# A change to a kernel

A Trainium2 kernel in raw Bass. Each change is traced through the code before it is run; then its result is given, and at the end why.

## The inputs

From the reference program:

~~~python
D_MODEL = 1024
BATCH = 1
SEQ = 256
DEPTH = 1
MEM_LEN = 256
MEM_HEADS = 4
MEM_HEAD_DIM = D_MODEL // MEM_HEADS
A_HEADS = 8
A_HEAD_DIM = 64
A_WIDTH = A_HEADS * A_HEAD_DIM
MOBA_BLOCK = 256
MOBA_TOPK = 3
B_HEADS = 4
B_QK_DIM = 64
B_V_DIM = 2 * B_QK_DIM
B_QK_WIDTH = B_HEADS * 2 * B_QK_DIM
B_WIDTH = B_HEADS * B_V_DIM
MIX_WIDTH = A_WIDTH + B_WIDTH
IN_WIDTH = 3 * A_WIDTH + 2 * B_QK_WIDTH + B_WIDTH
IN_SPLITS = [A_WIDTH, 2 * A_WIDTH, 3 * A_WIDTH, 3 * A_WIDTH + B_QK_WIDTH, 3 * A_WIDTH + 2 * B_QK_WIDTH]
N_ATT_HEADS = A_HEADS + B_HEADS
REL_BUCKETS = 32
REL_MAX_DIST = 128
D_FF = -(-8 * D_MODEL // (3 * 256)) * 256
Q_BLOCK = 128
EPS = 1e-6
NEG_INF = -1e30
DEPTH_2 = 2
N_A = DEPTH_2 // 2
N_B = DEPTH_2 - N_A
N_MEM = 256
HEAD_DIM = 64
RWKV_HEADS = 12
RWKV_DIM = RWKV_HEADS * HEAD_DIM
MEM_DIM = MEM_HEADS * HEAD_DIM
MIX_WIDTH_2 = RWKV_DIM + MEM_DIM
DECAY_LORA = 64
AAA_LORA = 64
MV_LORA = 32
GATE_LORA = 128
A_IN = RWKV_IN + MEM_DIM
MLA_HEADS = 12
def setup_inputs(seed=0):
    out = dict(first_inputs(seed))
    for name, value in second_inputs(seed + 1).items():
        if name != "x":
            out[name + "_2"] = value
    return out
def setup_inputs(seed=0):
    import zlib
    import numpy as np
    out = dict(_drawn_inputs(seed))
    spreads = {}
    factors = {'moba_out_g': 3.377,
     'diff_subln_g': 3.821,
     'cross_norm_g': 8.0,
     'mem_norm_g': 8.0,
     'ffn_norm_g': 3.448,
     'mem_norm_g_2': 8.0,
     'a_norm1_g_2': 2.951,
     'a_aaa_bias_2': 3.092,
     'a_lnx_g_2': 6.161,
     'a_lnx_b_2': 4.619,
     'a_norm2_g_2': 3.496,
     'kv_norm_g_2': 8.0,
     'kv_latent_g_2': 8.0,
     'b_norm1_g_2': 8.0,
     'b_q_norm_g_2': 8.0,
     'b_norm2_g_2': 4.796,
     'final_norm_g_2': 2.857}
    for name, (base, spread) in spreads.items():
        noise = np.random.default_rng([zlib.crc32(name.encode()), seed]).standard_normal(out[name].shape)
        drawn = base * np.exp(spread * noise) if base else spread * noise
        out[name] = __import__('jax').numpy.asarray(drawn.astype(out[name].dtype))
    for name, factor in factors.items():
        out[name] = (out[name] * factor).astype(out[name].dtype)
    return out
~~~

## The kernel

This version passes the check below. Parts that the changes do not touch are left out, as marked.

~~~python
import math
import numpy as np
import concourse.bass as bass
from concourse import mybir
F32 = mybir.dt.float32
F32R = mybir.dt.float32r
I32 = mybir.dt.int32
ACT = mybir.ActivationFunctionType
ALU = mybir.AluOpType
AX = mybir.AxisListType
P = 128
S = 256
NT = S // P
D = 1024
KT = D // P
# ... lines 16 to 21 left out
RING = 4
UNIT = 2048
AHEAD = 3
A_HEADS, B_HEADS, MEM_HEADS, RW_HEADS, MLA_HEADS = 8, 4, 4, 12, 12
# ... lines 26 to 38 left out
        self.first, self.count, at = {}, stages, 0
        for stage, n in stages.items():
            self.first[stage] = at
            at += n
    def at(self, stage, n):
        assert 0 <= n < self.count[stage], (stage, n)
        return self.sem, self.step * (self.first[stage] + n + 1)
    def all(self, stage):
        return self.at(stage, self.count[stage] - 1)
# ... lines 48 to 50 left out
    def at(self, chain, n):
        return self.chains[chain].at("all", n)
    def all(self, chain):
        return self.chains[chain].all("all")
# ... lines 55 to 58 left out
        self.engine, self.sem, self.n = engine, nc.alloc_semaphore(name), 0
# ... lines 60 to 98 left out
    units, of = [], {}
    for name, job in JOBS.items():
        of[name] = []
# ... lines 102 to 133 left out
TURNS = {"mix": FULL, "mem": FULL, "mixed": FULL, "mem2": FULL, "oc": FULL, "lat": [(0, 0, 2), (1, 0, 2)],
         "qlat": [(0, 0, 4), (1, 0, 4)], "bmix": FULL}
SPLITS = {"cross": 1, "ffn0": 1, "n1": 1, "ffn1": 1, "kvb": 2, "ffn2": 1}
class Kernel:
    def __init__(self, nc, t, out_dram, total_units):
        self.nc, self.t, self.out_dram = nc, t, out_dram
        self.units, self.of = schedule()
# ... lines 141 to 148 left out
        turns = {n: len(g) for n, g in TURNS.items()}
        self.loaded = [nc.alloc_semaphore(f"weights_loaded_{s}") for s in range(RING)]
        self.hi_done = nc.alloc_semaphore("weights_hi")
        self.lo_done = nc.alloc_semaphore("weights_lo")
        self.used = nc.alloc_semaphore("weights_used")
        self.io_x = nc.alloc_semaphore("x_loaded")
        self.io_mem = [nc.alloc_semaphore(f"mem_loaded_{n}") for n in range(2)]
# ... lines 156 to 170 left out
        self.squares = Signal(nc, "squares_summed", mix=2, mem=2, moba=2, sub=8, mem2=2, lat=2, qlat=2)
        self.rstd_done = Signal(nc, "inverse_rms", **norms)
        self.normed = Signal(nc, "rows_normed", moba=2, sub=8, lat=2, qlat=2)
# ... lines 174 to 190 left out
        self.turned = Signal(nc, "blocks_turned", **turns)
        self.ch_hi = Signal(nc, "channels_hi", **turns)
        self.ch_lo = Signal(nc, "channels_lo", **turns)
        self.x_gained = Signal(nc, "channels_gained", mix=4, mem=4, mem2=4)
# ... lines 195 to 235 left out
        both = 2 * LEVELS
# ... lines 237 to 267 left out
    def work(self, name, kb, shape, dtype=F32):
        size = 4 * int(np.prod(shape[1:]))
        assert kb * KB + size <= self.arena_size, (name, kb * KB + size, self.arena_size)
        return self.nc.alloc_sbuf_tensor_at(name, shape, dtype, offset=int(self.arena + kb * KB))
    def memory(self):
# ... lines 273 to 275 left out
        self.w_raw = nc.alloc_sbuf_tensor_at("w_raw", [P, RING, UNIT], F32, offset=ring_at)
        self.w_lo = nc.alloc_sbuf_tensor_at("w_lo", [P, RING, UNIT], F32R, offset=ring_at)
        self.w_hi = self.sb("w_hi", [P, RING, UNIT], F32R)
        self.x, self.xn = self.sb("x", [P, KT, S]), self.sb("xn", [P, NT, D])
        at = nc.sbuf_base + (-nc.sbuf_base) % 64
# ... lines 281 to 292 left out
        self.cols = self.sb("cols", [P, 64])
# ... lines 294 to 299 left out
        self.lnx_eps, self.unit = self.sb("lnx_eps", [P, 1]), self.sb("unit", [P, C])
# ... lines 301 to 306 left out
        work = self.work
# ... lines 308 to 311 left out
        self.bank = [nc.alloc_psum_tensor(f"bank{b}", [P, 512], F32)[:, :] for b in range(8)]
# ... lines 313 to 325 left out
        self.MG = work("mem_channels_gained", 32, [P, KT, S])
# ... lines 327 to 332 left out
        self.mem2, self.mem2_squares = work("mem2_rows", 56, [P, NT, D]), work("mem2_squares", 44, [P, NT, D])
# ... lines 334 to 340 left out
        self.gates, self.values = work("gates", 54, [P, 2, 2, S]), work("values", 58, [P, 2, 2, S])
# ... lines 342 to 362 left out
        self.rhs, self.state = work("rhs", 44, [P, 2, RWB, C]), work("state", 80, [P, NC, RWB, C])
# ... lines 364 to 367 left out
        self.KH, self.KL = work("kv_channels_hi", 8, [P, KT, S], F32R), work("kv_channels_lo", 16, [P, KT, S], F32R)
        self.ckr, self.bproj = work("latent_rows", 24, [P, NT, 288]), work("b_proj", 27, [P, NT, 768])
        self.causal = work("causal", 0, [P, 384])
        self.LH, self.LL = work("latent_hi", 33, [P, 2, S], F32R), work("latent_lo", 35, [P, 2, S], F32R)
# ... lines 372 to 377 stand in the diff
        _, _, c0, width, _ = JOBS[name]
        if name in ("ck0", "ck1"):
            return self.proj[:, tok, c0:c0 + width]
        dst = {"in": self.proj, "cv": self.cross_v, "cq": self.cq, "kv": self.kv, "bi": self.bproj,
               "bq": self.qr}[name[:2]]
        return (self.ckr if name == "kvd" else dst)[:, tok, c0:c0 + width]
    def turn_source(self, stage, tok, k):
        src = {"mem": self.mem1, "mem2": self.mem2}.get(stage, self.xn)
        return src[:, tok, k * P:(k + 1) * P]
    def turn_target(self, stage):
# ... lines 388 to 394 stand in the diff
    def split_gain(self, stage, part, b):
        if stage == "n1":
            return self.gn1[:, b:b + 1]
        return self.gain_cols(("kv", "b1")[part] if stage == "kvb" else stage, b)
# ... lines 399 to 401 left out
        if stage in ROW_NORMS:
# ... lines 403 to 411 left out
    def attention(self, tag):
        n, step, bias = ATTENTIONS[tag]
        spans = (P, S) if bias else (S, S)
        dv = {"b": P, "c": 256}.get(tag, 64)
        return n, step, spans, (0, spans[0]), sum(spans), dv
# ... lines 417 to 437 left out
        at, w = {"a": (0, 64), "b": (512, P), "c": (0, 256), "l": (0, 64)}.get(tag, (RW, 64))
# ... lines 439 to 450 left out
        if stage in ("qk_a", "qk_b"):
# ... lines 452 to 465 left out
def recurrence_order():
# ... lines 467 to 484 stand in the diff
def removal_side(c):
# ... lines 486 to 488 left out
def tensor_program(k):
    nc, PE, bank, ident = k.nc, k.nc.tensor, k.bank, k.ident[:, :]
    def matmul(out, lhs, rhs, start, stop):
        return nc.tensor.matmul(out, lhs, rhs, start=start, stop=stop)
    def warm(n, b):
        for _ in range(n):
            nc.tensor.transpose(bank[b][:, 0:P], ident, ident)
    def turns(stage, groups, *after):
        for sem, value in after:
# ... lines 498 to 505 stand in the diff
            t.then_inc(k.turned.sem, 1)
    known = set()
    def turned_ready(stage, tok, kk, low):
        n = next(n for n, g in enumerate(TURNS[stage]) if g[0] == tok and g[1] <= kk < g[1] + g[2])
        if (stage, n, low) not in known:
            known.add((stage, n, low))
            PE.wait_ge(*(k.ch_lo if low else k.ch_hi).at(stage, n))
    def split_ready(stage, part, kk, low):
        if (stage, part, kk, low) not in known:
# ... lines 515 to 517 left out
    def product(name, i, x, turned=None, split=None):
# ... lines 519 to 540 left out
        for p_, (low, w) in enumerate(((0, k.w_hi), (1, k.w_hi), (0, k.w_lo))):
# ... lines 542 to 549 left out
    def job(name, x, turned=None, split=None):
        for i in range(len(k.of[name])):
            product(name, i, x, turned, split)
    def channel_block(out, u, cols, k0, n, pitch, x, start, stop, turned=None, split=None):
        s = u % RING
        for p_, (low, w) in enumerate(PASSES):
# ... lines 556 to 564 left out
    def channel_product(name, i, x, turned=None, split=None):
# ... lines 566 to 575 left out
    def channel_job(name, x, turned=None, split=None):
        for i in range(len(k.of[name])):
            channel_product(name, i, x, turned, split)
    def mean_squares(stage):
        PE.wait_ge(*k.sums.all(stage))
        for j in range(2 if stage == "n1" else 1):
            for tok in range(NT):
                c = 2 * j + tok
                m = matmul(bank[7][:, c:c + 1], k.R[:, j, tok * P:(tok + 1) * P], k.mean_col[:, 0:1], True, True)
        m.then_inc(k.ms.sem, 1)
    def broadcast(stage):
        PE.wait_ge(*k.diag.all(stage))
        for j in range(4 if stage == "n1" else 2):
            m = matmul(bank[7][:, j * P:(j + 1) * P], k.ones[:, :], k.diag_at[:, j, :], True, True)
        m.then_inc(k.r_made.sem, 1)
    def kept(name):
        PE.wait_ge(*k.rows_v.all(name))
        if name in k.rows_a.count:
            PE.wait_ge(*k.rows_a.all(name))
    def heads_turned(stage, blocks, banks=(4, 5, 6, 7), freed=()):
# ... lines 596 to 604 left out
    def attention(tag, between=None, after=0):
# ... lines 606 to 641 left out
    def one_unit(names, x, freed, turned_of=None):
        state = {"n": 0}
        flat = [(name, i) for name in names for i in range(len(k.of[name]))]
        def go():
            if state["n"] == len(flat):
                return
            name, i = flat[state["n"]]
            state["n"] += 1
            if i == 0:
                at = names.index(name)
                if at or freed:
                    kept(names[at - 1] if at else freed)
            product(name, i, x[name], (turned_of or {}).get(name))
        return go
    X, M, L, Q = (k.XH, k.XL), (k.MH, k.ML), (k.LH, k.LL), (k.QH, k.QL)
    PE.wait_ge(*k.pool_once.at("ident", 0))
    warm(18, 4)
    PE.wait_ge(k.io_mix, 16)
# ... lines 660 to 665 stand in the diff
        b = bank[2 + h % 6]
        if h == 1:
            PE.wait_ge(*k.dve_once.at("mixcols", 0))
        if 2 <= h < 6:
            PE.wait_ge(*k.x_gained.at("mix", h - 2))
            PE.wait_ge(*k.x_kept.at("mix", h - 2))
        if h >= 6:
# ... lines 673 to 679 stand in the diff
    kept("in0")
    job("in2", X)
    kept("in1")
# ... lines 683 to 689 left out
    beside = ["in3", "in4", "in5", "ck0", "ck1", "cv0", "cv1"]
    unit = one_unit(beside, {n: X if n[0] == "i" else M for n in beside}, "in2", {"ck0": "mem"})
    def beside_a(i):
        if i == 1:
# ... lines 694 to 696 left out
            nc.tensor.transpose(bank[3][:, 0:ROWS_LOADED], k.vector_rows[0:ROWS_LOADED, :], k.ident[0:ROWS_LOADED, 0:ROWS_LOADED])
# ... lines 698 to 719 stand in the diff
    turns("mixed", (0, 1), k.normed.all("moba"))
    turns("mixed", (2, 3), k.normed.all("sub"))
    channel_job("out0", k.OC["mixed"], "mixed")
    turns("mem2", (0, 1, 2, 3), (k.io_mem[1], 16))
    PE.wait_ge(*k.o.all("b"))
    channel_job("out1", k.OC["mixed"])
    PE.wait_ge(*k.x_gained.all("mem2"))
    heads_turned("ck", column_blocks(k.proj, 0, 8))
    PE.wait_ge(*k.added.at("cross", 1))
# ... lines 729 to 746 stand in the diff
    kept("kv_m0")
    kept("kv_m1")
    for n in range(2):
        PE.wait_ge(*k.ch_hi.at("oc", n))
        PE.wait_ge(*k.ch_lo.at("oc", n))
# ... lines 752 to 757 left out
    def feed_forward(n):
        name, stage = f"ff{n}", f"ffn{n}"
# ... lines 760 to 770 left out
        def way_back(pair):
# ... lines 772 to 774 left out
            for m_ in range(KT):
                for p_, (low, w) in enumerate(PASSES):
                    if m_ == 0 and low:
                        PE.wait_ge(*k.hid_lo.at(name, pair))
# ... lines 779 to 782 left out
                if pair == NPAIR - 1 and m_ in (1, 3, 5):
                    m.then_inc(k.blocks.sem, 1)
            m.then_inc(k.used, 1)
        for pair in range(NPAIR):
# ... lines 787 to 794 stand in the diff
                way_back(pair - 1)
# ... lines 796 to 798 left out
    for g in range(6):
        if g >= 2:
            PE.wait_ge(*k.raw_made.at("ain", 2 * (g - 2) + 1))
        for i in range(len(k.of[f"ain{g}"])):
# ... lines 803 to 809 stand in the diff
        s, x = u % RING, k.OC["amix"]
        PE.wait_ge(k.lo_done, u + 1)
        for m_ in tiles:
            for p_, (low, w) in enumerate(PASSES):
                if ready is not None and m_ == 0 and p_ != 1:
                    PE.wait_ge(*(k.o_lo if low else k.o_hi).at("chunk", ready))
# ... lines 816 to 825 left out
        way_part(name, 1, range(4), (0, 1, 2, 3), False, True, None if g else NC).then_inc(k.used, 1)
# ... lines 827 to 862 stand in the diff
    kept("bq2")
# ... lines 864 to 873 stand in the diff
# ... lines 874 to 877 left out
    PE.wait_ge(*k.added.at("last", 0))
    for b in range(KT):
        PE.wait_ge(*k.ch_squares.at("last", b))
# ... lines 881 to 891 left out
    nc, PE, bank, ident = k.nc, k.nc.tensor, k.bank, k.ident[:, :]
# ... lines 893 to 960 left out
    for piece, n, level in recurrence_order():
# ... lines 962 to 985 left out
        elif piece in ("values", "rhs"):
# ... lines 987 to 1076 left out
def vector_program(k):
    nc, V, bank = k.nc, k.nc.vector, k.bank
    split = {"n": 0, "end": k.of["aout0"][0][0]}
    def lo(n):
        while split["n"] < min(n, split["end"]):
            u = split["n"]
            s = u % RING
# ... lines 1084 to 1089 stand in the diff
            V.wait_ge(*k.rstd_done.at(stage, tok))
            V.scalar_tensor_tensor(out=k.xn[:, tok, 0:width], in0=rows[:, tok, 0:width], scalar=k.rstd_cols(stage)[:, tok:tok + 1],
                                   in1=k.gain_of({"qlat": "q"}.get(stage, stage)), op0=ALU.mult,
                                   op1=ALU.mult).then_inc(k.normed.sem, 1)
    def channels_lo(stage, turns):
        hi, low = k.turn_target(stage)
        for n in turns:
            tok, k0, m = TURNS[stage][n]
            cols = (slice(None), slice(k0, k0 + m), slice(tok * P, (tok + 1) * P))
            V.wait_ge(*k.ch_hi.at(stage, n))
            V.tensor_tensor(low[cols], bank[k.turn_bank(stage, n)][:, 0:m * P].rearrange("p (k t) -> p k t", k=m),
                            hi[cols].bitcast(F32), ALU.subtract).then_inc(k.ch_lo.sem, 1)
    def gained(stage, n, rows):
        tok, k0, m = TURNS[stage][n]
        V.wait_ge(*k.turned.at(stage, n))
        V.tensor_tensor(rows[:, k0:k0 + m, tok * P:(tok + 1) * P],
                        bank[k.turn_bank(stage, n)][:, 0:m * P].rearrange("p (k t) -> p k t", k=m),
                        k.gain_cols(stage)[:, k0:k0 + m].unsqueeze(2).to_broadcast((P, m, P)), ALU.mult).then_inc(k.x_gained.sem, 1)
    def gained_lo(stage, n, rows):
        hi, low = k.turn_target(stage)
        tok, k0, m = TURNS[stage][n]
        cols = (slice(None), slice(k0, k0 + m), slice(tok * P, (tok + 1) * P))
        V.wait_ge(*k.ch_hi.at(stage, n))
        V.tensor_tensor(low[cols], rows[cols], hi[cols].bitcast(F32), ALU.subtract).then_inc(k.ch_lo.sem, 1)
    def gained_split(stage, rows):
        for n in range(len(TURNS[stage])):
            gained(stage, n, rows)
            gained_lo(stage, n, rows)
    def product(name, i):
        u = k.of[name][i][0]
        lo(u + 1)
        lo(u + AHEAD)
    def rows_of(name):
        _, _, _, width, banks = JOBS[name]
        norm = k.job_norm(name)
        V.wait_ge(*k.tok0.at(name, 0))
        if norm is not None:
            V.wait_ge(*k.rstd_done.at(norm, 0))
        for c in range(0, width, 512):
            w = min(512, width - c)
            rows, made = k.job_rows(name, 0)[:, c:c + w], bank[banks[c // 512]][:, 0:w]
            if norm is None:
                V.tensor_copy(rows, made).then_inc(k.rows_v.sem, 1)
            else:
                V.tensor_scalar(rows, made, k.rstd_cols(norm)[:, 0:1], None, ALU.mult).then_inc(k.rows_v.sem, 1)
    def job(name):
        for i in range(len(k.of[name])):
            product(name, i)
        rows_of(name)
    def split_lo(stage, part, b):
        hi, low = k.split_target(stage, part)
        V.wait_ge(*k.x_hi.at(stage, KT * part + b))
        V.scalar_tensor_tensor(out=low[:, b, :], in0=k.x[:, b, :], scalar=k.split_gain(stage, part, b), in1=hi[:, b, :].bitcast(F32),
                               op0=ALU.mult, op1=ALU.subtract).then_inc(k.x_lo.sem, 1)
# ... lines 1144 to 1148 left out
        stage = RESIDUAL[name]
# ... lines 1150 to 1162 left out
    def sum_blocks(stage, j=0):
        V.wait_ge(*k.ch_squares.at(stage, 9 if j else 1))
        V.tensor_reduce(out=k.R[:, j, :], in_=k.sq[stage + "_2" * j][:, :, :].rearrange("p k t -> p t k"), axis=AX.X,
                        op=ALU.add).then_inc(k.sums.sem, 1)
    def mean_squares(stage):
        n = 4 if stage == "n1" else 2
        V.wait_ge(*k.ms.all(stage))
        V.tensor_copy(k.ch_ms[:, CH_NORMS.index(stage), 0:n], bank[4 if stage == "last" else 7][:, 0:n]).then_inc(k.ms_kept.sem, 1)
    def heads_copied(stage, n, dst, rows=P):
        V.wait_ge(*k.ht_turned.at(stage, n))
        V.tensor_copy(dst, bank[k.heads_bank(stage, n)][0:rows, :].rearrange("p (k t) -> p k t", k=2)).then_inc(k.ht_v.sem, 1)
    def attention(tag, between=None, finish=None):
# ... lines 1175 to 1202 left out
        for i in range(n + 2 + (finish is not None)):
            if i < n:
                for h in range(i * step, (i + 1) * step):
# ... lines 1206 to 1218 left out
                    else:
                        L = b[:, 0:total]
# ... lines 1221 to 1245 left out
    def one_unit(names, rows):
        flat, state = [(name, i) for name in names for i in range(len(k.of[name]))], {"n": 0}
        def go():
            if state["n"] == len(flat):
                return
            name, i = flat[state["n"]]
            state["n"] += 1
            product(name, i)
            if i == len(k.of[name]) - 1:
                rows(name)
        return go
# ... lines 1257 to 1262 left out
    for n in range(2):
        gained_lo("mix", n, k.XG)
    lo(1)
    for n in range(2, 4):
# ... lines 1267 to 1278 stand in the diff
    V.tensor_tensor(k.lprod[:, :, :], lv[:, :, 0, :], lv[:, :, 1, :], ALU.mult).then_inc(k.dve_once.sem, 1)
    V.wait_ge(*k.dve_once.at("lam", 0))
    V.tensor_reduce(out=k.lamb[:, 0:2], in_=k.lprod[:, :, :], axis=AX.X, op=ALU.add).then_inc(k.dve_once.sem, 1)
# ... lines 1282 to 1288 left out
    unit = one_unit(["in3", "in4", "in5", "ck0", "ck1", "cv0", "cv1"], rows_of)
    def beside_a(i):
        if i == 1:
# ... lines 1292 to 1295 left out
            V.wait_ge(*k.pe_once.at("cols", 0))
            n = KT * len(CHANNEL_GAINS)
            V.tensor_copy(k.cols[:, 0:ROWS_LOADED], bank[3][:, 0:ROWS_LOADED]).then_inc(k.dve_once.sem, 1)
# ... lines 1299 to 1315 stand in the diff
            rows = k.xn[:, tok, 512 + P * i:640 + P * i]
            V.wait_ge(*k.rstd_done.at("sub", 2 * i + tok))
            V.scalar_tensor_tensor(out=rows, in0=rows, scalar=k.rstd2[:, 2 * i + tok:2 * i + tok + 1], in1=k.gain_of("sub"),
                                   op0=ALU.mult, op1=ALU.mult).then_inc(k.normed.sem, 1)
# ... lines 1320 to 1322 left out
    gained_split("mem2", k.MG)
    residual_job("out1", 4)
    sum_blocks("cross")
# ... lines 1326 to 1333 stand in the diff
    heads_copied("cq", 3, k.cqT[:, 6:8, :])
# ... lines 1335 to 1338 left out
            V.tensor_scalar(k.mem_v[n][:, tok, :], bank[tok][:, 256:512], k.rstd_cols("mem2")[:, tok:tok + 1], None,
                            ALU.mult).then_inc(k.rows_v.sem, 1)
    unit = one_unit(["kv_m0", "kv_m1"], memory_values)
# ... lines 1342 to 1346 left out
    def feed_forward(n):
        name, stage = f"ff{n}", f"ffn{n}"
        R = k.R[:, 0:1, :].to_broadcast((P, 2, S))
        def pairs(b):
            return bank[b][:, :].rearrange("p (k t) -> p k t", k=2)
# ... lines 1352 to 1360 stand in the diff
            else:
                V.wait_ge(*k.hid_lo.at(name, pair - 1))
            V.tensor_tensor(k.gates[:, par, :, :], pairs(2 * par), R, ALU.mult).then_inc(k.gate_scaled.sem, 1)
            V.wait_ge(k.used, u + 2)
            V.tensor_tensor(k.values[:, par, :, :], pairs(2 * par + 1), R, ALU.mult).then_inc(k.up_scaled.sem, 1)
            if pair:
                lo(u + 2 + AHEAD)
            V.wait_ge(*k.silu.at(name, pair))
            V.wait_ge(*k.up_scaled.at(name, pair))
            V.tensor_tensor(k.values[:, par, :, :], k.gates[:, par, :, :], k.values[:, par, :, :], ALU.mult).then_inc(k.hidden.sem, 1)
            V.wait_ge(*k.hid_hi.at(name, pair))
            V.tensor_tensor(k.HL[:, par, :, :], k.values[:, par, :, :], k.HH[:, par, :, :].bitcast(F32),
                            ALU.subtract).then_inc(k.hid_lo.sem, 1)
# ... lines 1374 to 1379 left out
    for g in range(6):
# ... lines 1381 to 1387 stand in the diff
            raw_channels(k, 0, R2)
# ... lines 1389 to 1393 left out
        for b in range(2 * (g - 2), 2 * (g - 1)) if g >= 2 else ():
# ... lines 1395 to 1401 stand in the diff
    V.wait_ge(*k.dve.so_far())
# ... lines 1403 to 1412 left out
        k.dve.mark(V.scalar_tensor_tensor(out=red, in0=around, scalar=-part, in1=src, op0=ALU.mult, op1=ALU.add))
# ... lines 1414 to 1424 left out
    sum_blocks("kvb")
# ... lines 1426 to 1439 stand in the diff
            if tok:
# ... lines 1441 to 1447 left out
            k.dve.mark(V.tensor_tensor(t1, k.tmp[:, 0, 0:heads, :], k.tmp[:, 1, 0:heads, :], ALU.subtract))
            V.tensor_tensor(t2, k.tmp[:, 2, 0:heads, :], k.tmp[:, 3, 0:heads, :], ALU.add).then_inc(k.dve_once.sem, 1)
# ... lines 1450 to 1456 stand in the diff
    V.wait_ge(*k.rows_a.all("bq2"))
    V.wait_ge(*k.rows_v.all("bq2"))
# ... lines 1459 to 1473 left out
        V.tensor_scalar(k.xn[:, 0, 512 * half:512 * half + 512], bank[half][:, :], k.rstd_cols("last")[:, 0:1], None,
                        ALU.mult).then_inc(k.last_rows_v.sem, 1)
def raw_channels(k, g, R):
    V, name = k.nc.vector, f"ain{g}"
    for n, b0 in enumerate(range(4 * g, min(4 * g + 4, 22), 2)):
# ... lines 1479 to 1489 left out
        k.dve.mark(V.tensor_tensor(k.sh[:, b0:b0 + 2, :], k.raw[:, b0:b0 + 2, 0:S], k.raw[:, b0:b0 + 2, 1:S + 1], ALU.subtract))
        V.wait_ge(*k.dve.so_far())
# ... lines 1492 to 1498 stand in the diff
    def columns(name):
        return k.cols[:, COL_OF[name]:COL_OF[name] + RWB]
# ... lines 1501 to 1505 left out
        V.tensor_tensor_scan(out=cs[:, b, :, :].rearrange("p c t -> p (c t)"), data0=k.reset[:, :, :].rearrange("p c t -> p (c t)"),
                             data1=k.sig[:, b, :, :].rearrange("p c t -> p (c t)"), initial=0.0, op0=ALU.mult,
                             op1=ALU.add).then_inc(k.dve_once.sem, 1)
# ... lines 1509 to 1521 left out
        V.scalar_tensor_tensor(out=o, in0=o, scalar=-1.0, in1=bank[1 + n][:, :], op0=ALU.mult, op1=ALU.mult).then_inc(k.dve_once.sem, 1)
# ... lines 1523 to 1537 left out
        k.dve.mark(V.scalar_tensor_tensor(out=additions(half), in0=of_chunks(lr, half), scalar=-1.0, in1=decays(k.up, half, 1),
                                          op0=ALU.mult, op1=ALU.mult))
# ... lines 1540 to 1608 left out
    for piece, n, level in recurrence_order():
# ... lines 1610 to 1639 left out
        elif piece == "state":
# ... lines 1641 to 1648 stand in the diff
            V.wait_ge(*k.m_hi.all("one"))
            low, hi = k.OC["amix"][1][:, RWB:KT, :], k.OC["amix"][0][:, RWB:KT, :]
            V.tensor_tensor(low, bank[7][:, :].rearrange("p (k t) -> p k t", k=2), hi.bitcast(F32), ALU.subtract).then_inc(k.m_lo.sem, 1)
        elif piece == "y":
# ... lines 1653 to 1674 left out
    V, made = k.nc.vector, k.bank[5][removal_side(n), 0:RWB * C].rearrange("p (b v) -> p b v", b=RWB)
# ... lines 1676 to 1683 left out
def scalar_program(k):
    nc, A, bank = k.nc, k.nc.scalar, k.bank
    split = {"n": 0, "end": k.of["aout0"][0][0]}
    def hi(n):
        while split["n"] < min(n, split["end"]):
            u = split["n"]
            s = u % RING
            A.wait_ge(k.loaded[s], 16 * (u // RING + 1))
            if u >= RING:
                A.wait_ge(k.used, u - RING + 1)
            A.activation(k.w_hi[:, s, :], k.w_raw[:, s, :], ACT.Copy).then_inc(k.hi_done, 1)
            split["n"] += 1
    def squares(stage, rows, width, junk=None):
        for tok in range(NT):
            A.activation((k.xn if junk is None else junk)[:, tok, 0:width], rows[:, tok, 0:width], ACT.Square,
                         scale=float(width) ** -0.5, accum_out=k.rstd_cols(stage)[:, tok:tok + 1]).then_inc(k.squares.sem, 1)
    def channels_hi(stage, turns):
        high, _ = k.turn_target(stage)
        for n in turns:
            tok, k0, m = TURNS[stage][n]
            A.wait_ge(*k.turned.at(stage, n))
            A.activation(high[:, k0:k0 + m, tok * P:(tok + 1) * P],
                         bank[k.turn_bank(stage, n)][:, 0:m * P].rearrange("p (k t) -> p k t", k=m),
                         ACT.Copy).then_inc(k.ch_hi.sem, 1)
    def gained_hi(stage, gained, groups=(0, 1, 2, 3)):
        high, _ = k.turn_target(stage)
        for n in groups:
            tok, k0, m = TURNS[stage][n]
            cols = (slice(None), slice(k0, k0 + m), slice(tok * P, (tok + 1) * P))
            A.wait_ge(*k.x_gained.at(stage, n))
            A.activation(high[cols], gained[cols], ACT.Copy).then_inc(k.ch_hi.sem, 1)
    def product(name, i):
        u = k.of[name][i][0]
        hi(u + 1)
        hi(u + AHEAD)
    def rows_of(name):
        _, _, _, width, banks = JOBS[name]
        per, norm = -(-width // 512), k.job_norm(name)
        A.wait_ge(k.used, k.of[name][-1][0] + 1)
        if norm is not None:
            A.wait_ge(*k.rstd_done.all(norm))
        for c in range(0, width, 512):
            w = min(512, width - c)
            A.activation(k.job_rows(name, 1)[:, c:c + w], bank[banks[per + c // 512]][:, 0:w], ACT.Copy,
                         scale=1.0 if norm is None else k.rstd_cols(norm)[:, 1:2]).then_inc(k.rows_a.sem, 1)
    def job(name):
        for i in range(len(k.of[name])):
            product(name, i)
        rows_of(name)
    def split_hi(stage, part, b):
        high, _ = k.split_target(stage, part)
# ... lines 1735 to 1746 left out
    def broadcast(stage):
        n = 2 if stage == "n1" else 1
        A.wait_ge(*k.r_made.all(stage))
        A.activation(k.R[:, 0:n, :], bank[7][:, 0:n * S].rearrange("p (k t) -> p k t", k=n), ACT.Copy).then_inc(k.r_kept.sem, 1)
    def heads_copied(stage, n, dst, rows=P):
        A.wait_ge(*k.ht_turned.at(stage, n))
        A.activation(dst, bank[k.heads_bank(stage, n)][0:rows, :].rearrange("p (k t) -> p k t", k=2), ACT.Copy).then_inc(k.ht_a.sem, 1)
    def attention(tag, between=None, finish=None):
        n, step, spans, off, total, dv = k.attention(tag)
        bias = ATTENTIONS[tag][2]
        for i in range(n + 2 + (finish is not None)):
            if i < n:
                for h in range(i * step, (i + 1) * step):
                    L = k.lbuf[:, h % 2, 0:total] if bias else bank[4 + h % 2][:, 0:total]
# ... lines 1761 to 1787 left out
    def one_unit(names, rows):
        flat, state = [(name, i) for name in names for i in range(len(k.of[name]))], {"n": 0}
        def go():
            if state["n"] == len(flat):
                return
            name, i = flat[state["n"]]
            state["n"] += 1
            product(name, i)
            if i == len(k.of[name]) - 1:
                rows(name)
        return go
# ... lines 1799 to 1801 left out
    nc.scalar.dma_start(k.hot[:, :], k.t["bucket_one_hot"]).then_inc(k.io_table, 16)
# ... lines 1803 to 1808 stand in the diff
    for n, (tok, k0, m) in enumerate(TURNS["mix"]):
        A.activation(k.x[:, k0:k0 + m, tok * P:(tok + 1) * P], bank[4 + n][:, :].rearrange("p (k t) -> p k t", k=m),
                     ACT.Copy).then_inc(k.x_kept.sem, 1)
# ... lines 1812 to 1822 stand in the diff
        skew = bass.AP(k.toep.tensor, P - 1 + at, [[RL - 1, P], [P * RL, NH], [1, n]])
        nc.scalar.dma_start(k.bias[:, :, tile * P:tile * P + n], skew).then_inc(k.io_bias, 16)
    product("in1", 1)
    rows_of("in1")
# ... lines 1827 to 1831 left out
    unit = one_unit(["in3", "in4", "in5", "ck0", "ck1", "cv0", "cv1"], rows_of)
    def beside_a(i):
        if i == 2:
            A.wait_ge(k.io_mem[0], 16)
            A.wait_ge(*k.dve_once.all("masks"))
# ... lines 1837 to 1854 stand in the diff
            at = slice(512 + P * i, 640 + P * i)
            A.activation(k.mem_squares[:, tok, at], k.xn[:, tok, at], ACT.Square, scale=float(P) ** -0.5,
                         accum_out=k.rstd2[:, 2 * i + tok:2 * i + tok + 1]).then_inc(k.squares.sem, 1)
# ... lines 1858 to 1860 left out
    A.wait_ge(k.io_mem[1], 16)
# ... lines 1862 to 1870 left out
    def memory_keys(name):
        n = int(name[-1])
        A.wait_ge(*k.rstd_done.all("mem2"))
        for tok in range(NT):
            A.wait_ge(*(k.tok0.at(name, 0) if tok == 0 else (k.used, k.of[name][-1][0] + 1)))
            A.activation(k.mk_rows[n][:, tok, :], bank[tok][:, 0:256], ACT.Copy,
                         scale=k.rstd_cols("mem2")[:, tok:tok + 1]).then_inc(k.rows_a.sem, 1)
    unit = one_unit(["kv_m0", "kv_m1"], memory_keys)
# ... lines 1879 to 1919 left out
# ... lines 1920 to 1938 stand in the diff
# ... lines 1939 to 1957 left out
    for half in range(2):
        A.wait_ge(*k.last_turned.at("last", half))
        A.activation(k.xn[:, 1, 512 * half:512 * half + 512], bank[2 + half][:, :], ACT.Copy,
                     scale=k.rstd_cols("last")[:, 1:2]).then_inc(k.last_rows_a.sem, 1)
def recurrence_scalar(k, attention, hi):
# ... lines 1963 to 2005 left out
    for piece, n, level in recurrence_order():
# ... lines 2007 to 2016 left out
        elif piece == "u":
            for q in range(2 if n < 2 else 1):
# ... lines 2019 to 2025 stand in the diff
            if n >= 2:
                A.wait_ge(*k.o_v.at("chunk", n - 2))
            A.activation(k.ysq[n % 2], bank[Y_BANK[n]][:, 0:RWB * C], ACT.Square, scale=0.125).then_inc(k.sq_a.sem, 1)
# ... lines 2029 to 2273 left out
~~~

## The check

Each version is built for the chip and then run in the instruction-level simulator with its race detector on. The run must end, and the outputs must be finite and agree with the reference within bounds. A version can fail by a data race, a semaphore race, a deadlock, NaN or inf, wrong values, a read of memory that it has not written, or a refusal by the build. The simulator fills memory that was never written with NaN and refuses most reads of bytes that still belong to an earlier tile. The race detector takes semaphore waits and drains, with what follows from them, as order. Queue order serves between TensorE's matmuls and transposes, except in the row-tile case below; on another engine it does not order a compute instruction's write after an earlier compute instruction's read, whatever the distance. It also counts as data races, when nothing orders them, two engines on one PSUM bank and 32-partition quadrant, reads included; two matmuls from different row tiles of one tiling mode into one bank and quadrant; and two Pool instructions in which different Q7 cores both read or both write the same 16 partitions, the cores being counted from each operand's start partition. A wait on an engine's compute instruction covers its earlier compute instructions. Most reads of SBUF or PSUM bytes last written under another tensor's name are refused, padding included.

## Change 1, to the kernel above

~~~diff
--- before.py
+++ after.py
@@ -372,6 +372,7 @@
         self.QH, self.QL = work("q_latent_hi", 37, [P, 4, S], F32R), work("q_latent_lo", 41, [P, 4, S], F32R)
         self.kv, self.qr = work("kv", 8, [P, NT, 2 * RW]), work("q", 45, [P, NT, MLA_HEADS * QK])
         self.tmp, self.kcat = work("rotate", 56.5, [P, 4, MLA_HEADS, 16]), work("k_cat", 60, [P, NT, MLA_HEADS * QK])
+        self.q_squares = work("q_squares", 60, [P, NT, 512])
         self.qmT1 = work("memory_queries_1", 54.5, [P, 2, S])
         self.q96, self.k96 = work("q_channels", 20, [QK, MLA_HEADS, S]), work("k_channels", 69.5, [QK, MLA_HEADS, S])
     def job_rows(self, name, tok):
@@ -388,7 +389,7 @@
         return {"mix": (self.XH, self.XL), "mem": (self.MH, self.ML), "mem2": (self.MH, self.ML), "lat": (self.LH, self.LL),
                 "qlat": (self.QH, self.QL)}.get(stage) or self.OC[stage]
     def turn_bank(self, stage, n):
-        return (0, 1)[n % 2] if stage == "mem" else 4 + n
+        return (6, 7, 0, 1)[n] if stage == "mem" else 4 + n
     def gain_cols(self, name, b=None):
         c0 = CHANNEL_GAINS[name][0]
         return self.gcols[:, c0:c0 + KT] if b is None else self.gcols[:, c0 + b:c0 + b + 1]
@@ -467,18 +468,19 @@
     order = []
     for level in range(1, LEVELS + 1):
         order += [("first", 0, level), ("first", 1, level)]
+        order += [("high", level - 1, 0)] if level <= 4 else []
         order += [("keys", level - 2, 0)] if 2 <= level < NC + 1 else [("batch", 2, 0)] if level == 1 else []
         order += [("second", 0, level), ("second", 1, level)]
         order += [("batch", 3, 0)] if level == 1 else [("rest", level - 2, 0)] if level < 4 else []
-    beside = [[("rhs", 0)], [("u", 0)], [("state", 0), ("unit", 0)], [("values", 1), ("rhs", 1)], [("u", 1), ("unit", 1)],
-              [("before", 0), ("y", 0)], [("state", 1), ("variance", 0)], [("before", 1), ("y", 1), ("unit", 2)],
-              [("values", 2), ("rhs", 2)], [("variance", 1), ("unit", 3)]]
+    beside = [[("rhs", 0), ("low", 0)], [("u", 0), ("low", 1)], [("state", 0), ("low", 2)], [("values", 1), ("rhs", 1), ("low", 3)],
+              [("u", 1), ("low", 4)], [("before", 0), ("y", 0), ("low", 5)], [("state", 1), ("variance", 0), ("low", 6)],
+              [("before", 1), ("y", 1), ("low", 7)], [("values", 2), ("rhs", 2)], [("variance", 1), ("low", 8)]]
     for level in range(1, LEVELS + 1):
         order += [("first", 2, level), ("first", 3, level)] + [(piece, n, 0) for piece, n in beside.pop(0)]
         order += [("second", 2, level), ("second", 3, level)] + [(piece, n, 0) for piece, n in beside.pop(0)]
     order += [(piece, n, 0) for piece, n in (
-        ("u", 2), ("memory", 0), ("state", 2), ("scale", 0), ("values", 3), ("rhs", 3), ("before", 2), ("scale", 1), ("u", 3), ("y", 2),
-        ("before", 3), ("y", 3), ("variance", 2), ("way", 0), ("variance", 3), ("way", 1), ("scale", 2), ("scale", 3))]
+        ("u", 2), ("memory", 0), ("low", 9), ("state", 2), ("scale", 0), ("low", 10), ("values", 3), ("rhs", 3), ("low", 11), ("before", 2),
+        ("scale", 1), ("u", 3), ("low", 12), ("low", 13), ("y", 2), ("before", 3), ("low", 14), ("low", 15), ("y", 3), ("variance", 2), ("way", 0), ("variance", 3), ("way", 1), ("scale", 2), ("scale", 3))]
     return order
 def key_side(c):
     return slice(C * (c % 2), C * (c % 2) + C)
@@ -498,8 +500,6 @@
             PE.wait_ge(sem, value)
         for n in groups:
             tok, k0, m = TURNS[stage][n]
-            if stage == "mem" and n >= 2:
-                PE.wait_ge(*k.x_gained.at("mem", n - 2))
             b = bank[k.turn_bank(stage, n)]
             for j in range(m):
                 t = nc.tensor.transpose(b[:, j * P:(j + 1) * P], k.turn_source(stage, tok, k0 + j), ident)
@@ -660,6 +660,7 @@
     nc.tensor.transpose(bank[3][:, 0:KT], k.gain_rows[0:KT, :], k.ident[0:KT, 0:KT]).then_inc(k.pe_once.sem, 1)
     turns("mix", (0, 1, 2, 3), (k.io_x, 16))
     first_product(X)
+    product("in0", 1, X, "mix")
     PE.wait_ge(*k.act_once.all("table"))
     PE.wait_ge(*k.dve_once.at("table", 0))
     for h in range(NH):
@@ -673,7 +674,6 @@
             PE.wait_ge(*(k.line_a if h % 2 else k.line_v).at("heads", (h - 6) // 2))
         matmul(b[:, 0:RL], k.tab_hi[:, h:h + 1].to_broadcast((NB, P)), k.hot_r[:, :], True, False)
         matmul(b[:, 0:RL], k.tab_lo[:, h:h + 1].to_broadcast((NB, P)), k.hot_r[:, :], False, True).then_inc(k.bias_made.sem, 1)
-    product("in0", 1, X, "mix")
     PE.wait_ge(*k.line_v.at("heads", 3))
     PE.wait_ge(*k.line_a.at("heads", 3))
     job("in1", X)
@@ -698,22 +698,28 @@
             nc.tensor.transpose(bank[3][:, P:P + n], k.gain_rows[0:n, :], k.ident[0:n, 0:n]).then_inc(k.pe_once.sem, 1)
         if i == 2:
             PE.wait_ge(*k.dve_once.at("cols", 1))
-        if i == 4:
-            kept("in4")
-            turns("mem", (0, 1, 2, 3), (k.io_mem[0], 16))
-            PE.wait_ge(*k.x_gained.all("mem"))
-        if i < A_HEADS:
+        if i < 6:
             unit()
     attention("a", beside_a)
     PE.wait_ge(*k.rows_v.all("in5"))
     PE.wait_ge(*k.rows_a.all("in5"))
     PE.wait_ge(*k.pt.all("a"))
     heads_turned("qk_b", column_blocks(k.proj, 1536, 4), (4, 5), ([k.biased.at("a", 6)], [k.biased.at("a", 7)]))
+    turns("mem", (0, 1, 2, 3), (k.io_mem[0], 16))
     heads_turned("qk_b", column_blocks(k.proj, 2048, 4), (4, 5), ([k.ht_a.at("qk_b", 0)], [k.ht_v.at("qk_b", 0)]))
     PE.wait_ge(*k.ht_a.all("qk_b"))
     PE.wait_ge(*k.ht_v.all("qk_b"))
     PE.wait_ge(*k.o.all("a"))
-    attention("b", lambda i: unit())
+    for n in range(2, 4):
+        PE.wait_ge(*k.ch_hi.at("mem", n))
+        PE.wait_ge(*k.ch_lo.at("mem", n))
+    for n in range(2):
+        PE.wait_ge(*k.x_gained.at("mem", n))
+    def beside_b(i):
+        unit()
+        if i in (1, 3):
+            unit()
+    attention("b", beside_b)
     PE.wait_ge(*k.biased.all("b"))
     PE.wait_ge(*k.pt.all("b"))
     kept("cv1")
@@ -729,18 +735,18 @@
     product("cq0", 0, X, split=("cross", 0))
     PE.wait_ge(*k.ht_a.all("ck"))
     PE.wait_ge(*k.ht_v.all("ck"))
+    product("cq0", 1, X, split=("cross", 0))
     mean_squares("cross")
-    product("cq0", 1, X, split=("cross", 0))
     PE.wait_ge(*k.added.at("cross", 3))
     job("cq1", X)
-    kept("cq0")
+    unit = one_unit(["kv_m0", "kv_m1"], {"kv_m0": M, "kv_m1": M}, "cq0", {"kv_m0": "mem2"})
+    unit()
     kept("cq1")
     PE.wait_ge(*k.ms_kept.all("cross"))
     heads_turned("cq", column_blocks(k.cq, 0, 8))
     PE.wait_ge(*k.ht_a.all("cq"))
     PE.wait_ge(*k.ht_v.all("cq"))
-    unit = one_unit(["kv_m0", "kv_m1"], {"kv_m0": M, "kv_m1": M}, None, {"kv_m0": "mem2"})
-    attention("c", lambda i: unit())
+    attention("c", lambda i: unit() if i else None)
     PE.wait_ge(*k.exped.all("c"))
     PE.wait_ge(*k.pt.all("c"))
     turns("oc", (0, 1, 2, 3), k.o.all("c"))
@@ -787,8 +793,10 @@
             PE.wait_ge(*(k.added.at(stage, 2 * pair + 1) if pair < 2 else k.up_scaled.at(name, pair - 2)))
             for i in range(2):
                 gates_and_values(pair, i)
-                if pair == 0:
-                    (broadcast if i else mean_squares)(stage)
+                if (pair, i) == (0, 1):
+                    mean_squares(stage)
+                if (pair, i) == (1, 0):
+                    broadcast(stage)
             if pair == 1:
                 PE.wait_ge(*k.r_kept.all(stage))
             if pair:
@@ -803,7 +811,7 @@
             channel_product(f"ain{g}", i, X, split=("n1", 0))
             if (g, i) == (0, 1):
                 mean_squares("n1")
-            if (g, i) == (1, 0):
+            if (g, i) == (1, 1):
                 broadcast("n1")
     def way_part(name, i, tiles, kks, start, final=False, ready=None):
         u, k0, _ = k.of[name][i]
@@ -827,36 +835,36 @@
     feed_forward(1)
     PE.wait_ge(*k.up_scaled.all("ff1"))
     product("kvd", 0, (k.KH, k.KL), split=("kvb", 0))
+    product("kvd", 1, (k.KH, k.KL), split=("kvb", 0))
     mean_squares("kvb")
-    product("kvd", 1, (k.KH, k.KL), split=("kvb", 0))
     job("bin0", X, split=("kvb", 1))
-    warm(18, 4)
-    turns("lat", (0, 1), k.normed.all("lat"))
     kept("kvd")
     job("bin1", X)
-    PE.wait_ge(*k.ch_lo.all("lat"))
-    warm(18, 4)
-    turns("qlat", (0, 1), k.normed.all("qlat"))
+    turns("lat", (0, 1), k.normed.all("lat"))
+    kept("bin0")
     kept("bin1")
-    PE.wait_ge(*k.ch_lo.all("qlat"))
     PE.wait_ge(*k.ms_kept.all("kvb"))
     heads_turned("m1", column_blocks(k.bproj, 512, 2), (6,))
+    product("kvu0", 0, L, "lat")
+    turns("qlat", (0, 1), k.normed.all("qlat"))
     PE.wait_ge(*k.ht_a.all("m1"))
-    kept("bin0")
+    PE.wait_ge(*k.ch_lo.all("qlat"))
     ups = ["kvu0", "kvu1", "bq0", "bq1", "bq2"]
     def beside_m1(i):
-        if i < len(ups):
-            if i:
-                kept(ups[i - 1])
-            product(ups[i], 0, L if ups[i][0] == "k" else Q, "lat" if ups[i][0] == "k" else "qlat")
+        if 1 <= i + 1 < len(ups):
+            kept(ups[i])
+            product(ups[i + 1], 0, L if ups[i + 1][0] == "k" else Q, "lat" if ups[i + 1][0] == "k" else "qlat")
     attention("m1", beside_m1)
     PE.wait_ge(*k.exped.all("m1"))
     PE.wait_ge(*k.pt.all("m1"))
+    warm(8, 2)
     PE.wait_ge(*k.act_once.all("kcat"))
     PE.wait_ge(*k.pool_once.all("k_rot"))
     def head_blocks(src):
         return [(src[:, tok, QK * h:QK * (h + 1)], QK) for h in range(MLA_HEADS) for tok in range(NT)]
     heads_turned("l", head_blocks(k.kcat), (4, 5, 6, 7), [[], [], [], [], [k.ht_v.at("l", 0)], [k.ht_a.at("l", 0)]])
+    PE.wait_ge(*k.o.all("m1"))
+    warm(10, 2)
     PE.wait_ge(*k.dve_once.all("q_turned"))
     kept("bq0")
     kept("bq1")
@@ -864,10 +872,10 @@
     heads_turned("l", head_blocks(k.qr), (4, 5, 6, 7),
                  [[k.ht_v.at("l", 2)], [k.ht_a.at("l", 2)], [k.ht_v.at("l", 1)], [k.ht_a.at("l", 1)],
                   [k.ht_v.at("l", 3)], [k.ht_a.at("l", 3)]])
+    warm(6, 2)
     PE.wait_ge(*k.ht_v.all("l"))
     PE.wait_ge(*k.ht_a.all("l"))
-    PE.wait_ge(*k.o.all("m1"))
-    attention("l")
+    attention("l", lambda i: warm(8, 0) if i == 0 else None)
     PE.wait_ge(*k.biased.all("l"))
     PE.wait_ge(*k.pt.all("l"))
     turns("bmix", (0, 1, 2, 3), k.o.all("l"), k.o.all("m1"))
@@ -1084,6 +1092,14 @@
             V.wait_ge(k.hi_done, u + 1)
             V.tensor_tensor(k.w_lo[:, s, :], k.w_raw[:, s, :], k.w_hi[:, s, :].bitcast(F32), ALU.subtract).then_inc(k.lo_done, 1)
             split["n"] += 1
+    def low_part(u, n):
+        s, cols = u % RING, slice(n * UNIT // 4, (n + 1) * UNIT // 4)
+        assert split["n"] == u
+        V.wait_ge(k.hi_done, u + 1)
+        low = V.tensor_tensor(k.w_lo[:, s, cols], k.w_raw[:, s, cols], k.w_hi[:, s, cols].bitcast(F32), ALU.subtract)
+        if n == 3:
+            low.then_inc(k.lo_done, 1)
+            split["n"] += 1
     def norm_rows(stage, rows, width):
         V.wait_ge(*k.gain_loaded({"qlat": "q"}.get(stage, stage)))
         for tok in range(NT):
@@ -1267,12 +1283,14 @@
         gained_lo("mix", n, k.XG)
     V.wait_ge(*k.act_once.at("table", 0))
     V.tensor_tensor(k.tab_lo[:, :], k.tab[:, :], k.tab_hi[:, :].bitcast(F32), ALU.subtract).then_inc(k.dve_once.sem, 1)
-    product("in0", 0)
+    lo(k.of["in0"][1][0] + 1)
+    rows_of("in0")
     for h in range(0, NH, 2):
         V.wait_ge(*k.bias_made.at("heads", h))
         V.tensor_copy(k.line[:, h, :], bank[2 + h % 6][:, 0:RL]).then_inc(k.line_v.sem, 1)
-    product("in0", 1)
-    rows_of("in0")
+        if h == 4:
+            lo(k.of["in1"][0][0] + 1)
+    lo(k.of["in0"][1][0] + AHEAD)
     job("in1")
     V.wait_ge(*k.gain_loaded("lambda"))
     lv = k.gain_of("lambda").rearrange("p (a b d) -> p a b d", a=2, b=2)
@@ -1299,17 +1317,23 @@
             V.tensor_copy(k.gcols[:, KT:n], bank[3][:, P + KT:P + n]).then_inc(k.dve_once.sem, 1)
             V.wait_ge(*k.dve_once.at("cols", 1))
             V.tensor_tensor(k.gn1[:, :], k.gain_cols("n1"), k.gain_cols("final"), ALU.mult).then_inc(k.dve_once.sem, 1)
-        if i == 4:
-            gained_split("mem", k.MG)
-        if i < A_HEADS:
+        if i < 6:
             unit()
     attention("a", beside_a)
     heads_copied("qk_b", 1, k.qT[:, 2:4, :])
+    gained("mem", 0, k.MG)
+    gained("mem", 1, k.MG)
     heads_copied("qk_b", 3, k.kT[:, 2:4, :])
+    gained("mem", 2, k.MG)
+    gained("mem", 3, k.MG)
+    for n in range(4):
+        gained_lo("mem", n, k.MG)
     def beside_b(i):
         if i == 0:
             norm_rows("moba", k.xn, 512)
         unit()
+        if i in (1, 3):
+            unit()
     def head_norm(i):
         V.wait_ge(*k.gain_loaded("sub"))
         for tok in range(NT):
@@ -1326,8 +1350,8 @@
     heads_copied("ck", 1, k.cross_kT[:, 2:4, :])
     heads_copied("ck", 3, k.cross_kT[:, 6:8, :])
     product("cq0", 0)
+    product("cq0", 1)
     mean_squares("cross")
-    product("cq0", 1)
     rows_of("cq0")
     job("cq1")
     heads_copied("cq", 1, k.cqT[:, 2:4, :])
@@ -1352,9 +1376,9 @@
         for pair in range(NPAIR):
             par, u = pair % 2, k.of[name][2 * pair][0]
             lo(u + AHEAD)
+            lo(u + 1 + AHEAD)
             if pair == 0:
                 mean_squares(stage)
-            lo(u + 1 + AHEAD)
             V.wait_ge(*k.gate_made.at(name, pair))
             if pair == 0:
                 V.wait_ge(*k.r_kept.all(stage))
@@ -1381,7 +1405,7 @@
         name = f"ain{g}"
         for i in range(len(k.of[name])):
             product(name, i)
-            if (g, i) == (1, 0):
+            if (g, i) == (0, 1):
                 mean_squares("n1")
         if g == 1:
             V.wait_ge(*k.r_kept.all("n1"))
@@ -1395,7 +1419,7 @@
             V.scalar_tensor_tensor(out=k.x[:, b, :], in0=k.x[:, b, :], scalar=k.gain_cols("final", b), in1=k.R[:, 0, :], op0=ALU.mult,
                                    op1=ALU.mult).then_inc(k.x1.sem, 1)
     split["end"] = k.total_units
-    recurrence_vector(k, attention, lo)
+    recurrence_vector(k, attention, low_part)
     rope, red = k.rope, k.rope[:, 2, :, :]
     angle, around = rope[:, 0, :, :], rope[:, 1, :, :]
     k.dve.mark(V.tensor_copy(k.posf[:, :], k.posi[:, :]))
@@ -1426,14 +1450,17 @@
     for b in range(KT):
         split_lo("kvb", 1, b)
     product("kvd", 0)
+    product("kvd", 1)
     mean_squares("kvb")
-    product("kvd", 1)
     rows_of("kvd")
-    job("bin0")
+    product("bin0", 0)
+    product("bin0", 1)
     norm_rows("lat", k.ckr, 256)
+    rows_of("bin0")
+    job("bin1")
     channels_lo("lat", (0, 1))
-    job("bin1")
     norm_rows("qlat", k.bproj, 512)
+    job("kvu0")
     channels_lo("qlat", (0, 1))
     def rotate(src, heads, stage):
         for tok in range(NT):
@@ -1450,7 +1477,7 @@
     V.wait_ge(*k.rows_a.all("kvd"))
     V.wait_ge(*k.act_once.at("cos", 0))
     rotate(k.ckr[:, :, 256:288].unsqueeze(2), 1, "k_turned")
-    last = ["kvu0", "kvu1", "bq0", "bq1", "bq2"]
+    last = ["kvu1", "bq0", "bq1", "bq2"]
     attention("m1", lambda i: job(last[i]) if i < len(last) else None)
     V.wait_ge(*k.rows_a.all("bq0"))
     V.wait_ge(*k.rows_a.all("bq1"))
@@ -1492,7 +1519,7 @@
         for b in (b0, b0 + 1):
             V.scalar_tensor_tensor(out=k.sh[:, b, :], in0=k.sh[:, b, :], scalar=k.col("a_shift_mu_2", b),
                                    in1=k.raw[:, b, 1:S + 1], op0=ALU.mult, op1=ALU.add).then_inc(k.dve_once.sem, 1)
-def recurrence_vector(k, attention, lo):
+def recurrence_vector(k, attention, low_part):
     nc, V, bank, sh = k.nc, k.nc.vector, k.bank, k.sh
     rB, kB = sh[:, 0:RWB, :], sh[:, RWB:2 * RWB, :]
     kk, lr, cs, ar = k.kk, k.lr, k.cs, k.ar
@@ -1641,8 +1668,8 @@
             V.wait_ge(*k.st_p.at("chunk", n))
             V.tensor_tensor(k.state[:, n + 1, :, :], bank[6][:, 0:RWB * C].rearrange("p (b v) -> p b v", b=RWB),
                             k.state_factor[:, :, n:n + 1].to_broadcast((P, RWB, C)), ALU.mult).then_inc(k.st_v.sem, 1)
-        elif piece == "unit":
-            lo(k.of["aout0"][0][0] + n + 1)
+        elif piece == "low":
+            low_part(k.of["aout0"][0][0] + n // 4, n % 4)
         elif piece in ("rhs", "u") and n >= 2:
             kept_by_dve(k, piece, n)
         elif piece == "memory":
@@ -1803,6 +1830,7 @@
     gained_hi("mix", k.XG, (0, 1))
     hi(1)
     gained_hi("mix", k.XG, (2, 3))
+    hi(2)
     A.wait_ge(k.io_table, 32)
     A.activation(k.tab_hi[:, :], k.tab[:, :], ACT.Copy).then_inc(k.act_once.sem, 1)
     A.activation(k.hot_r[:, :], k.hot[:, :], ACT.Copy).then_inc(k.act_once.sem, 1)
@@ -1812,11 +1840,11 @@
     A.wait_ge(k.io_x, 16)
     squares("mix", k.xn, D, k.mem_squares)
     product("in0", 0)
+    rows_of("in0")
     for h in range(1, NH, 2):
         A.wait_ge(*k.bias_made.at("heads", h))
         A.activation(k.line[:, h, :], bank[2 + h % 6][:, 0:RL], ACT.Copy).then_inc(k.line_a.sem, 1)
     product("in0", 1)
-    rows_of("in0")
     product("in1", 0)
     A.wait_ge(k.io_lines, 16 * NH // 4)
     for tile, (at, n) in enumerate(((P, P), (0, S))):
@@ -1837,18 +1865,19 @@
             A.wait_ge(*k.dve_once.at("cols", 0))
             A.wait_ge(*k.dve_once.all("lam"))
             squares("mem", k.mem1, D, k.mem_squares)
-        if i == 4:
-            gained_hi("mem", k.MG)
-        if i < A_HEADS:
+        if i < 6:
             unit()
     attention("a", beside_a)
     heads_copied("qk_b", 0, k.qT[:, 0:2, :])
     heads_copied("qk_b", 2, k.kT[:, 0:2, :])
+    gained_hi("mem", k.MG)
     def beside_b(i):
         if i == 0:
             A.wait_ge(*k.o.all("a"))
             squares("moba", k.xn, 512, k.mem_squares)
         unit()
+        if i in (1, 3):
+            unit()
     def head_norm(i):
         A.wait_ge(*k.o.at("b", i))
         for tok in range(NT):
@@ -1920,19 +1949,21 @@
     for b in range(KT):
         split_hi("kvb", 1, b)
     job("kvd")
-    job("bin0")
+    product("bin0", 0)
     A.wait_ge(*k.rows_v.all("kvd"))
     A.wait_ge(*k.rows_a.all("kvd"))
-    squares("lat", k.ckr, 256)
-    channels_hi("lat", (0, 1))
-    job("bin1")
+    product("bin0", 1)
+    squares("lat", k.ckr, 256, k.q_squares)
+    rows_of("bin0")
     A.wait_ge(*k.rows_v.all("bin0"))
     A.wait_ge(*k.rows_a.all("bin0"))
-    A.wait_ge(*k.turned.all("lat"))
-    squares("qlat", k.bproj, 512)
+    squares("qlat", k.bproj, 512, k.q_squares)
+    job("bin1")
+    channels_hi("lat", (0, 1))
+    heads_copied("m1", 0, k.qmT1[:, :, :])
+    job("kvu0")
     channels_hi("qlat", (0, 1))
-    heads_copied("m1", 0, k.qmT1[:, :, :])
-    last = ["kvu0", "kvu1", "bq0", "bq1", "bq2"]
+    last = ["kvu1", "bq0", "bq1", "bq2"]
     attention("m1", lambda i: job(last[i]) if i < len(last) else None)
     kcat = k.kcat[:, :, :].rearrange("p t (h d) -> p t h d", d=QK)
     for name in ("kvu0", "kvu1"):
@@ -2019,7 +2050,7 @@
                 A.wait_ge(*k.u_p.at(f"q{q}", n))
                 A.activation(solutions(k, n, q), bank[4 + q][removal_side(n), 0:RWB * C].rearrange("p (b v) -> p b v", b=RWB),
                              ACT.Copy).then_inc(k.u_a.of(f"q{q}"), 1)
-        elif piece == "unit":
+        elif piece == "high":
             hi(k.of["aout0"][0][0] + n + 1)
         elif piece == "y":
             A.wait_ge(*k.y_p.at("chunk", n))
~~~

### Trace

1. Hunks in order.
- `q_squares`: 4 KiB at 60 KB, above `kcat`.
- `turn_bank`: mem goes to banks 6, 7, 0, 1. The wait inside `turns` goes.
- `recurrence_order`: "unit" becomes "high" 0-3 and "low" 0-15.
- PE start: `product("in0", 1)` moves before the bias matmuls.
- PE: mem turns move after the first qk_b turn; eight units run beside attention b.
- PE cross: mean squares moves later, and one kv_m unit runs before attention c.
- PE `ff` and `n1`: broadcasts move later.
- PE tail: the lat, qlat and kvu0 order changes, `warm` calls go to banks 2 and 0, and `o.all("m1")` moves.
- DVE and ACT: mirrored orders, `low_part`, and squares into `q_squares`.

2. Start. Does the early in0 close a cycle? ACT runs `hi(1)`, `gained_hi`, `hi(2)`. DVE `lo(k.of["in0"][1][0] + 1)` is `lo(2)` and needs `hi_done` 2. ACT `rows_of("in0")` needs `used` 2, which PE gives before any bias matmul. At h == 4 DVE's `lo(3)` needs `hi_done` 3, which ACT gave in `product("in0", 0)` through `hi(u + AHEAD)`. `lo(4)` follows ACT's `product("in0", 1)`. PE waits on lines 0 at h = 6, and DVE sends them earlier. No cycle. Bias matmuls use banks 2 to 7, and at h = 2 to 5 the reuse of 4 to 7 keeps its `x_gained` and `x_kept` waits.

3. Unit counts. A 512-column job over eight k tiles holds 4096 columns, two units. Six units (in3-in5) run in a; ck0, ck1, cv0, cv1 need eight. With four steps and two trailing trips, b supplies six calls plus two at i = 1, 3: eight, on all three engines.

4. Mem turns. Banks 0 and 1 held in5; PE waits `rows_v.all("in5")` and `rows_a.all("in5")` first. For banks 6 and 7 PE has passed `pt.all("a")`. ck0 may then overwrite banks 0 and 1 only after gained 2 and 3. `PE.wait_ge(*k.ch_lo.at("mem", n))` for n = 3 is a DVE increment after all four `gained` calls, so it covers them. DVE's order (heads 1, gained 0 and 1, heads 3, gained 2 and 3) follows PE's order. Stage order in `x_gained`, `turned` and `ch_hi` stays mix, mem, mixed.

5. Cross and attention c. The early `unit()` runs kv_m0 unit 0 after `kept("cq0")`. Weight unit kv_m0/0 is within `lo(u + AHEAD)` of cq1's last unit, so DVE supplies it before its head copies. Three more calls at i = 1, 2, 3 finish four units. Closed.

6. ff. DVE's pair 0 waits `r_kept`, which now needs PE's `gates_and_values(1, 0)`. That product needs unit u0+2; DVE has done `lo(u0+4)` and holds no wait on `gate_made` before it. The (1, 0) gates use the other parity's banks, and bank 7 holds the statistics. For n1, unit (1, 1) is the fourth; `lo(u + AHEAD)` at (1, 0) covers it before DVE waits `r_kept`. ACT's lines there are left out, but a lookahead of three covers its side as well.

7. Recurrence. "high" n calls `hi(u0 + n + 1)` for n = 0..3 in the first phase. `low_part(u0 + n // 4, n % 4)` runs 0..15 in order, columns 0:512 up to 1536:2048. Only n == 3 increments `lo_done` and `split["n"]`, so `assert split["n"] == u` holds. A wait on that increment covers the three earlier parts. Each raw quarter is read after `hi_done` u+1, and only that quarter's bytes are replaced through `w_lo`. Low 15 stands before "way" 0. Closed.

8. Latent part. Does `q_squares` (60 to 64 KB) meet live bytes? `tmp` ends at 59.5, `qmT1` at 56.5. `values` (58 to 62) is read by DVE in ff1, before the `rows_v.all("kvd")` wait that precedes the squares. Lat and qlat squares overlap, but `A.wait_ge(*k.rows_a.all("bin0"))` covers the lat pair. `kcat` is filled after these squares. The limit does not move, since `kcat` ends at 69.

9. xn. DVE's `norm_rows("qlat")` overwrites rows that PE turned for lat. `channels_lo("lat", (0, 1))` waits `ch_hi`, hence `turned`, first. Banks 4 and 5 for the qlat turns: `product("kvu0", 0, L, "lat")` waits hi and lo for both tokens, replacing `ch_lo.all("lat")`. PE waits `ch_lo.all("qlat")` before attention logits. In the attention, i = 0..3 runs `ups[1..4]`, matching `last[0..3]`. No cycle: DVE reaches kvu0 after normed qlat, and ACT turns to `channels_hi("qlat")` after its kvu0 rows.

10. Warm transposes write `bank[b][:, 0:P]`. `warm(8, 0)` in attention l follows `kept("bq2")`, so bank 0 is free. `warm(8, 2)` follows only `exped.all("m1")` and `pt.all("m1")`. Who reads bank 2 then? The lines of `attention` that name its output banks are left out. Printed uses narrow them: jobs beside it use 0 and 1, unbiased logits `bank[4 + h % 2]`, and banks 4 to 7 are reused for "l" turns after `pt.all("m1")` without any `o` wait. `channel_job("out1")` waits `k.o.all("b")` where out0 does not. Outputs therefore appear to lie in banks 2 and 3.

11. Does anything before `warm(8, 2)` cover those readings? `o` is signalled by the engine that evacuates the output; ACT waits `o.all("a")`, which points to DVE. Four heads with two trailing trips put the transpose of head 3 and the output of head 2 in one trip. The `pt` signal for head 3 enables PE's last product; it does not say that head 2's output was read, unless the omitted body reads it first. With outputs alternating over banks 2 and 3, head 2's is in bank 2. `PE.wait_ge(*k.o.all("m1"))` stands only before `warm(10, 2)`, after the first eight transposes. The PSUM page of the Trainium skill says that TensorE and VectorE on one bank and quadrant at once collide, without arbitration. Transposes also overwrite the unread output.

12. Could the later waits help? `kcat` and `k_rot` waits follow the warm-up, so they order nothing for it. `kept("bq1")` at i = 3 covers bq1's rows only. `warm(6, 2)` is after the `o` wait and is safe.

13. Weighing. The schedule, ring, turn and recurrence changes close. The open place is `warm(8, 2)` ahead of `o.all("m1")`, inferred from bank use since the attention body is left out. The forecast is a PSUM data race between those PE transposes and the read of an m1 output; a pass would need that output to be outside bank 2 or already read.

Verdict before the run: it fails with a data race (chance of passing: 40 in 100).

### Result

The version failed with a data race.

~~~text
PsumBankConflict: PSUM bank conflict (core 0): PE WRITE(bank2) and the earlier DVE READ(bank2) both use PSUM bank 2, partitions 0-31, and nothing orders them: the earlier instruction is DVE instruction #796 and engine PE is only synchronized with DVE instructions through #792.
Prior Instruction I-11238 : DVE TensorTensor wait:S[inverse_sums]>=23 out=[dt.float32@xn_set+896:[[2048, 128], [1024, 2], [1, 64]]] in=[dt.float32@bank2_set:[[512, 128], [1, 128]], dt.float32@stats_set+20:[[32, 128], [1, 2], [0, 64]]] op=AluOpType.mult  update:S[heads_out]++1
Current Instruction I-7399 :  PE Matmult wait:S[weights_t]>=24 out=[dt.float32@bank2_set:[[512, 128], [1, 128]]] in=[dt.float32@ident_set:[[128, 128], [1, 128]], dt.float32@ident_set:[[128, 128], [1, 128]]] start_tensor_calc=True stop_tensor_calc=True is_transpose=True tile_size=(128, 128) tile_position=(0, 0) 
~~~

## Trying a fix

Step 11 of the trace found this fault. DVE instruction #796 reads bank 2 into `xn_set+896`, head 2 of m1, while PE is synchronized only through #792. The bank 2 write is the first transpose of `warm(8, 2)`, so `o.all("m1")` must come before it.

~~~diff
--- before.py
+++ after.py
@@ -858,4 +858,5 @@
     PE.wait_ge(*k.exped.all("m1"))
     PE.wait_ge(*k.pt.all("m1"))
+    PE.wait_ge(*k.o.all("m1"))
     warm(8, 2)
     PE.wait_ge(*k.act_once.all("kcat"))
@@ -864,5 +865,4 @@
         return [(src[:, tok, QK * h:QK * (h + 1)], QK) for h in range(MLA_HEADS) for tok in range(NT)]
     heads_turned("l", head_blocks(k.kcat), (4, 5, 6, 7), [[], [], [], [], [k.ht_v.at("l", 0)], [k.ht_a.at("l", 0)]])
-    PE.wait_ge(*k.o.all("m1"))
     warm(10, 2)
     PE.wait_ge(*k.dve_once.all("q_turned"))
~~~

The wait covers the `heads_out` increments of all m1 heads, so every read of their output banks precedes the eight transposes. PE has issued every m1 product by then, and DVE finishes m1 before the later work, so no cycle should arise. `warm(10, 2)` and `warm(6, 2)` stay behind the wait. What remains is a second fault later in the tail, such as `warm(8, 0)` inside attention l, whose body is partly left out. Chance of passing: 80 in 100.

The patched version passed the check.

The pass confirms that an `o.all("m1")` wait before the first warm-up cures the fault; the patched version was not run on a chip. It also puts the first `heads_turned("l", ...)`, in banks 4 to 7, behind that wait, which that turn does not need. The try's "must come before it" is too strong, since a free bank, or a narrower wait that covers head 2's read, would also remove the reported conflict. That the message's transpose is the first of `warm(8, 2)` is likely, not shown.

## Why change 1 failed

The waits before a warm-up must cover the last read of the bank that it overwrites. `exped` and `pt` speak of softmax and turned weights, not of the output's reading.

Before the change nothing was warmed between attention m1 and its `o` wait; the tail's printed warm-ups stood before that attention and used bank 4.

A chip could be harmed: the PSUM page of the Trainium skill says that such a collision raises an error and that colliding reads return wrong data, and the transpose could also overwrite an unread output. No version was run on a chip.

The trace in hindsight. The forecast of the trace was right, and step 11 decided it.

Step 12 is false in `kept("bq1")` "covers bq1's rows only". By the check's rule a wait on a compute instruction covers the engine's earlier compute instructions too; it still falls short of the read that the message names.

Step 4 is false in saying that DVE's order "follows PE's order". PE turns mem 0 to 3 before the second qk_b group, while DVE copies heads 3 before gained 2; this makes no cycle. The step also puts `mixed` among the stages of `x_gained`, which are mix, mem and mem2.

Step 1 is wrong to put `q_squares` "above `kcat`": both start at 60 KB and overlap. Step 8 gives the reason that this is safe: `kcat` is filled later.

Steps 10 and 11 guessed the output banks and the evacuating engine from left-out lines. The message confirms bank 2 and DVE for the output it names; bank 3 stays a guess.

To carry over. When warm-up transposes are added or a wait on attention outputs is moved, list the last reader of the warmed bank and check that a wait that covers that read stands before the first transpose into the bank; a wait on softmax or on transposed weights need not cover it.
